# A change to a kernel

A Trainium2 kernel in raw Bass. Each change is traced through the code before it is run; then its result is given, and at the end why.

## The inputs

From the reference program:

~~~python
D_MODEL = 1024
BATCH = 1
SEQ = 256
DEPTH = 2
MIX_WIDTH = D_MODEL
HEAD_DIM = 64
DA_WIDTH = MIX_WIDTH // 2
DA_HEADS = DA_WIDTH // (2 * HEAD_DIM)
SB_WIDTH = MIX_WIDTH - DA_WIDTH
SB_HEADS = SB_WIDTH // HEAD_DIM
ROPE_DIM = HEAD_DIM // 4
ROPE_THETA = 500000.0
Q_BLOCK = 128
N_GROUPS = 4
EXPERTS_PER_GROUP = 8
N_EXPERTS = N_GROUPS * EXPERTS_PER_GROUP
TOP_K_IN_GROUP = 2
EXPERT_FF = D_MODEL // 4
RMS_EPS = 1e-6
PROJ_WIDTH = 3 * DA_WIDTH + 3 * SB_WIDTH
SPLITS = [DA_WIDTH, 2 * DA_WIDTH, 3 * DA_WIDTH, 3 * DA_WIDTH + SB_WIDTH, 3 * DA_WIDTH + 2 * SB_WIDTH]
kernel_name = 'hybrid_diffattn_stickbreak_hmoe'
_drawn_inputs = setup_inputs
def setup_inputs(seed: int = 0) -> dict:
    key = jax.random.key(seed)
    ks = jax.random.split(key, 20)
    L, D = DEPTH, D_MODEL
    f32 = jnp.float32
    def normal(k, shape, scale):
        return jax.random.normal(k, shape, f32) * scale
    def gain(k, shape):
        return 1.0 + 0.02 * jax.random.normal(k, shape, f32)
    return {
        'x': normal(ks[0], (BATCH, SEQ, D), 1.0),
        'norm1_g': gain(ks[1], (L, D)),
        'w_in': normal(ks[2], (L, D, PROJ_WIDTH), D ** -0.5),
        'q_norm_g': gain(ks[3], (L, HEAD_DIM)),
        'k_norm_g': gain(ks[4], (L, HEAD_DIM)),
        'lambda_q1': normal(ks[5], (L, HEAD_DIM), 0.1),
        'lambda_k1': normal(ks[6], (L, HEAD_DIM), 0.1),
        'lambda_q2': normal(ks[7], (L, HEAD_DIM), 0.1),
        'lambda_k2': normal(ks[8], (L, HEAD_DIM), 0.1),
        'da_out_g': gain(ks[9], (L, 2 * HEAD_DIM)),
        'sb_out_g': gain(ks[10], (L, HEAD_DIM)),
        'w_out': normal(ks[11], (L, MIX_WIDTH, D), MIX_WIDTH ** -0.5),
        'norm2_g': gain(ks[12], (L, D)),
        'w_router_group': normal(ks[13], (L, D, N_GROUPS), D ** -0.5),
        'b_router_group': normal(ks[14], (L, N_GROUPS), 0.01),
        'w_router_expert': normal(ks[15], (L, D, N_EXPERTS), D ** -0.5),
        'b_router_expert': normal(ks[16], (L, N_EXPERTS), 0.01),
        'w_gate': normal(ks[17], (L, N_EXPERTS, D, EXPERT_FF), D ** -0.5),
        'w_up': normal(ks[18], (L, N_EXPERTS, D, EXPERT_FF), D ** -0.5),
        'w_down': normal(ks[19], (L, N_EXPERTS, EXPERT_FF, D), EXPERT_FF ** -0.5),
    }
def setup_inputs(seed=0):
    import zlib
    import numpy as np
    out = dict(_drawn_inputs(seed))
    spreads = {}
    factors = {'da_out_g': 2.68,
     'b_router_group': 7.639,
     'b_router_expert': 9.212,
     'sb_out_g': 3.746,
     'norm2_g': 3.092}
    for name, (base, spread) in spreads.items():
        noise = np.random.default_rng([zlib.crc32(name.encode()), seed]).standard_normal(out[name].shape)
        drawn = base * np.exp(spread * noise) if base else spread * noise
        out[name] = jnp.asarray(drawn.astype(out[name].dtype))
    for name, factor in factors.items():
        out[name] = (out[name] * factor).astype(out[name].dtype)
    return out
~~~

## The kernel

This version passes the check below. Parts that the changes do not touch are left out, as marked.

~~~python
import math
from contextlib import ExitStack
import concourse.bass as bass
import numpy as np
from concourse import mybir
F32 = mybir.dt.float32
I32 = mybir.dt.int32
ALU = mybir.AluOpType
ACT = mybir.ActivationFunctionType
AX = mybir.AxisListType
P = 128
D = 1024
SEQ = 256
DEPTH = 2
TT = SEQ // P
KC = D // P
HD = 64
PAIRS = 4
HALF = D // 2
GROUPS, PER_GROUP, EXPERTS = 4, 8, 32
FF = D // 4
FC = FF // P
LANES = 4
SLOTS = P // LANES
ROUNDS = SEQ // SLOTS
SETS = EXPERTS // LANES
LATE = SETS - 2
ROPE = HD // 8
ROPE_THETA = 500000.0
EPS = 1e-6
SCALE = HD ** -0.5
NEG = -1e30
# ... lines 33 to 46 left out
PROJ_BANK = [(4, 5), (6, 7), (4, 5), (6, 7), (4, 5), (4, 5)]
QKT_BANK = [(0, 1), (2, 3), (2, 3), (0, 1)]
DAS_BANK = [(0, 1), (2, 3), (0, 1)]
DAT_BANK = [6, 7, 6]
SB_BANK = [0, 1, 6, 7, 2, 3]
DAO_BANK = [2, 3]
SBO_BANK = [4, 5]
OT_BANK = [(0, 1), (6, 7)]
OP_BANK = [(2, 4), (3, 5)]
SC_BANK = [(4, 5), (6, 7)]
C_ID, C_GE, C_LT, C_ONE, C_MQ, C_MS, C_IOTA, C_REV, C_OFF, C_COS, C_SIN, C_END = np.cumsum(
# ... lines 58 to 76 left out
def decoder(nc, const, x, norm1_g, w_in, q_norm_g, k_norm_g, lambda_q1, lambda_k1, lambda_q2, lambda_k2,
            da_out_g, sb_out_g, w_out, norm2_g, w_router_group, b_router_group, w_router_expert,
            b_router_expert, w_gate, w_up, w_down, out):
    with ExitStack() as ctx:
        def sb(name, shape, dt=F32):
            return ctx.enter_context(nc.sbuf_tensor(name, shape, dt))
        def sem(name):
            return ctx.enter_context(nc.semaphore(name))
        wbuf = sb("wbuf", [P, SLOTS_W * SLOT])
        x_sb = sb("x_sb", [P, TT, D])
        xn = sb("xn", [P, TT, D])
        hTbuf = sb("hTbuf", [P, KC * SEQ])
        qkT = sb("qkT", [P, 4 * PAIRS * SEQ])
# ... lines 90 to 96 stand in the diff
        dag = sb("dag", [P, 2 * HD])
# ... lines 98 to 104 stand in the diff
        dmax = sb("dmax", [P, 3, 8])
        dsum = sb("dsum", [P, 3, 8])
        oss = sb("oss", [P, TT, 24])
        lg = sb("lg", [P, TT, GROUPS + EXPERTS])
        rs = sb("rs", [P, 8, TT])
        r4 = sb("r4", [P, 4, TT, GROUPS])
        rg4 = sb("rg4", [P, 4, TT * GROUPS])
        em = sb("em", [P, TT, EXPERTS])
        ev = sb("ev", [P, TT, EXPERTS])
        oh1 = sb("oh1", [P, TT, EXPERTS])
        oh2 = sb("oh2", [P, TT, EXPERTS])
        asg = sb("asg", [P, TT + 1, EXPERTS])
        wgt = sb("wgt", [P, TT, EXPERTS + LANES])
        pos = sb("pos", [P, TT, EXPERTS + LANES])
        posg = sb("posg", [P, TT, LANES])
        wgg = sb("wgg", [P, TT, LANES])
        cntf = sb("cntf", [P, SETS])
# ... lines 122 to 129 left out
        tri_lt = cst[:, C_LT:C_ONE]
        ones = cst[:, C_ONE:C_MQ]
        def over(ap, n):
            return ap.unsqueeze(1).broadcast_to([P, n, ap.shape[1]])
        hT = hTbuf[:, :].rearrange("p (k t) -> p k t", k=KC)
# ... lines 135 to 167 left out
        ps = [ctx.enter_context(nc.psum_tensor(f"bank{i}", [P, HALF], F32)) for i in range(8)]
        first_half, more_half = slice(0, FF), slice(FF, 2 * FF)
        SELW_BANK, ACT_BANK = 6, 7
        FIRST_GU, MORE_GU = 2, 3
        FIRST_DN, MORE_DN = (4, 5), (2, 3)
        zeros_ready = sem("zeros_ready")
        ident_in, const_in = sem("ident_in"), sem("const_in")
        x_in = [sem(f"x_in{t}") for t in range(TT)]
        g1_in = [sem(f"g1_in{l}") for l in range(DEPTH)]
        gains_in = [sem(f"gains_in{l}") for l in range(DEPTH)]
        par_in = [sem(f"par_in{l}") for l in range(DEPTH)]
        block_in = [sem(f"block_in{i}") for i in range(IN_BLOCKS + 2)]
        block0_rest_in = sem("block0_rest_in")
        gu_in, dn_in = [sem(f"gu_in{p}") for p in range(2)], sem("dn_in")
        out_done = sem("out_done")
        norm_r = sem("norm_r")
        hT_ps, hT_d, hT_a = sem("hT_ps"), sem("hT_d"), sem("hT_a")
        proj_ps, proj_out, gu_used = sem("proj_ps"), sem("proj_out"), sem("gu_used")
        qk_ss, qk_r, qk_normed = sem("qk_ss"), sem("qk_r"), sem("qk_normed")
        qkT_ps, qkT_d, qkT_a = sem("qkT_ps"), sem("qkT_d"), sem("qkT_a")
        lam_dot, lam_exp = sem("lam_dot"), sem("lam_exp")
        da_ps, da_max, da_exp, da_mix = sem("da_ps"), sem("da_max"), sem("da_exp"), sem("da_mix")
        daT_ps, daT_out, o_ps = sem("daT_ps"), sem("daT_out"), sem("o_ps")
        sb_ps, sb_abs, sb_ln, sb_sp = sem("sb_ps"), sem("sb_abs"), sem("sb_ln"), sem("sb_sp")
        sb_cum, sb_arg, sb_a = sem("sb_cum"), sem("sb_arg"), sem("sb_a")
# ... lines 193 to 201 stand in the diff
        x_first, x_more, x_moe, x_done = sem("x_first"), sem("x_more"), sem("x_moe"), sem("x_done")
        dn_used = sem("dn_used")
        def bcast(v, n):
            return v.unsqueeze(0).broadcast_to([P, n])
        def gain1(l):
            return norm1_g[l].rearrange("(p k) -> p k", k=KC)
        def gains(l):
            yield qkg[:, 0, :], bcast(q_norm_g[l], HD)
            yield qkg[:, 1, :], bcast(k_norm_g[l], HD)
            for n, v in enumerate((lambda_q1, lambda_k1, lambda_q2, lambda_k2)):
                yield lamv[:, n, :], bcast(v[l], HD)
        N_GAINS = 6 * 16
# ... lines 214 to 226 stand in the diff
        def counter(eng, name):
            c = eng.alloc_register(name)
            eng.reg_mov(c, 0)
            return c
        def further_rounds(eng, most, begun, one):
            with eng.If(most > SLOTS):
# ... lines 233 to 236 left out
                eng.drain()
        block = ctx.enter_context(nc.Block())
        @block.sync
        def _(sp_):
            def load_half(l, i, half):
                w, c = (w_in, ORDER[i] * HALF) if i < IN_BLOCKS else (w_out, (i - IN_BLOCKS) * HALF)
                src = w[l, :, c:c + HALF].rearrange("(p k) c -> p k c" if i < IN_BLOCKS else "(k p) c -> p k c", p=P)
                sp_.dma_start(slot(BLOCK_SLOT[i][half]).rearrange("p (k c) -> p k c", c=HALF),
                              src[:, half * KC // 2:(half + 1) * KC // 2, :])\
                   .then_inc(block0_rest_in if i == 0 and half else block_in[i], 16)
# ... lines 247 to 250 left out
            def load_gate(l, g, j):
                at = GATE_SLOT[g % 2][j]
                sp_.dma_start(slot(at), w_gate_e[set_at[g] * LANES + (l * EXPERTS + j)]).then_inc(gu_in[g % 2], 16)
            def load_up(l, g, j):
                at = UP_SLOT[g % 2][j]
                sp_.dma_start(slot(at), w_up_e[set_at[g] * LANES + (l * EXPERTS + j)]).then_inc(gu_in[g % 2], 16)
            def load_down(l, g, j):
                sp_.dma_start(slot(DOWN_SLOT[j]), w_down_e[set_at[g] * LANES + (l * EXPERTS + j)]).then_inc(dn_in, 16)
# ... lines 259 to 294 left out
            def load_further_sets(l):
                sp_.wait_ge(routed, l + 1)
# ... lines 297 to 321 left out
            sp_.dma_start(x_sb[:, 0, :], x[0, 0:P, :]).then_inc(x_in[0], 16)
            sp_.dma_start(ident, const[:, C_ID:C_GE]).then_inc(ident_in, 16)
            sp_.dma_start(g1T[:, :], gain1(0)).then_inc(g1_in[0], 16)
            sp_.dma_start(x_sb[:, 1, :], x[0, P:2 * P, :]).then_inc(x_in[1], 16)
            for i in range(IN_BLOCKS):
                load_block(0, i)
                if i == 1:
                    sp_.dma_start(cst[:, C_GE:], const[:, C_GE:]).then_inc(const_in, 16)
                    for dst, src in gains(0):
                        sp_.dma_start(dst, src).then_inc(gains_in[0], 16)
                    for dst, src in params(0):
                        sp_.dma_start(dst, src).then_inc(par_in[0], 16)
# ... lines 334 to 340 left out
            sp_.dma_start(out[0].rearrange("(t p) d -> p t d", p=P), x_sb[:, :, :]).then_inc(out_done, 16)
            sp_.wait_ge(out_done, 16)
        @block.gpsimd
        def _(pool):
            for l in range(1, DEPTH):
                pool.wait_ge(routed, l)
                nc.gpsimd.dma_start(g1T[:, :], gain1(l)).then_inc(g1_in[l], 16)
                for dst, src in gains(l):
                    nc.gpsimd.dma_start(dst, src).then_inc(gains_in[l], 16)
                pool.wait_ge(x_done, l)
                for dst, src in params(l):
                    nc.gpsimd.dma_start(dst, src).then_inc(par_in[l], 16)
        @block.scalar
        def _(act):
            act.preload_act_table_set("natural_log_exp_and_others")
            def scales(out_ap, in_ap, width):
                nc.scalar.activation(out_ap, in_ap, ACT.Ln, bias=EPS, scale=1.0 / width)
                act.drain()
                return nc.scalar.activation(out_ap, out_ap, ACT.Exp, scale=-0.5)
            def norm(l, t):
                nc.scalar.activation(y, x_sb[:, t, :], ACT.Square, accum_out=ssq[:, t:t + 1])
# ... lines 362 to 367 stand in the diff
                    last = nc.scalar.activation(hT[:, 4 + k, t * P:(t + 1) * P], ps[2 * t + 1][:, k * P:(k + 1) * P],
                                                ACT.Copy, scale=gain[:, 4 + k:5 + k])
                last.then_inc(hT_a, 1)
            def proj_tile(l, i, t):
                act.wait_ge(proj_ps, l * 12 + tile_number(i, t))
                if i in (2, 3):
                    act.wait_ge(qkT_ps, l * 8 + 2 * (i - 2) + 2)
                dst = stage[:, i % 2, t, :] if i < 4 else v_sb[:, t, i - 4, :]
                nc.scalar.activation(dst, ps[PROJ_BANK[i][t]][:, :], ACT.Copy, scale=rstd[:, t:t + 1]).then_inc(proj_out, 1)
# ... lines 377 to 386 left out
            def softmax_exp(l, u):
# ... lines 388 to 390 left out
                for e in range(2):
                    for h in range(heads):
                        c = e * heads + h
                        s = s_da[:, u, e, h * keys:(h + 1) * keys]
                        last = nc.scalar.activation(s, s, ACT.Exp, bias=dmax[:, u, c:c + 1],
                                                    accum_out=dsum[:, u, c:c + 1])
                act.drain().then_inc(da_exp, 1)
            def softplus_ln(l, ws):
                for w in ws:
                    n = SB_ORDER.index(w)
                    act.wait_ge(sb_abs, l * 6 + n + 1)
                    nc.scalar.activation(sp[w], sp[w], ACT.Exp)
                act.drain()
                for w in ws:
                    nc.scalar.activation(sp[w], sp[w], ACT.Ln, bias=1.0).then_inc(sb_ln, 1)
            def daT_copy(l, u):
                act.wait_ge(daT_ps, l * 3 + u + 1)
                nc.scalar.copy(aT[u], ps[DAT_BANK[u]][:, :].rearrange("p (b c) -> p b c", b=4)).then_inc(daT_out, 1)
            def break_exp(l, w):
                act.wait_ge(sb_arg, l * 6 + SB_ORDER.index(w) + 1)
                nc.scalar.activation(zm[:, w, :], zm[:, w, :], ACT.Exp).then_inc(sb_a, 1)
            def oT_half(l, t):
                act.wait_ge(oT_ps, l * 4 + 2 * t + 2)
# ... lines 414 to 421 stand in the diff
            def gate(s, n, bank):
                act.wait_ge(s["gu_ps"], n)
                nc.scalar.activation(eg, ps[bank][:, 0:FF], ACT.Exp, scale=-1.0).then_inc(s["gate_exp"], 1)
            def y_copy(s, n, bank, dst):
                act.wait_ge(s["dn1_ps"], n)
                nc.scalar.copy(dst[:, HALF:], ps[bank][:, :]).then_inc(s["y_a"], 1)
            begun = counter(act, "act_begun")
            def expert_set(l, pair, parity):
# ... lines 430 to 442 left out
                act.wait_ge(routed, l + 1)
# ... lines 444 to 453 left out
            for l in range(DEPTH):
# ... lines 455 to 464 left out
                nc.scalar.activation(lams[:, 2:4], lams[:, 0:2], ACT.Exp).then_inc(lam_exp, 1)
# ... lines 466 to 492 left out
                for t in range(TT):
                    act.wait_ge(o_ps, l * TT + t + 1)
                    nc.scalar.activation(osq[:, 2 * t, :], ps[DAO_BANK[t]][:, :], ACT.Square)
                    nc.scalar.activation(osq[:, 2 * t + 1, :], ps[SBO_BANK[t]][:, :], ACT.Square)
                    act.drain().then_inc(o_sq, 1)
                    act.wait_ge(o_ss, l * TT + t + 1)
                    scales(oss[:, t, 12:16], oss[:, t, 0:4], 2 * HD)
                    scales(oss[:, t, 16:24], oss[:, t, 4:12], HD)
                    act.drain().then_inc(o_r, 1)
                    if t == 0:
                        proj_tile(l, 5, 1)
# ... lines 504 to 513 stand in the diff
                nc.scalar.activation(rs[:, 5, :], rs[:, 4, :], ACT.Exp).then_inc(rt_exp, 1)
                gather_copy(first, l * SETS + 1, hgT)
                weights_copy(first, l * SETS + 1, selwT2[0], first_half)
                with act.Fori(0, SETS // 2) as pair:
                    for parity in range(2):
                        expert_set(l, pair, parity)
        @block.vector
        def _(dve):
            V = nc.vector
            gap = dve.drain
            def hT_half(n, t, gain):
# ... lines 525 to 535 stand in the diff
                heads = rows.rearrange("p (h c) -> p h c", c=HD)
                dve.wait_ge(proj_out, l * 12 + 2 * i + 2)
                V.tensor_tensor(sq, rows, rows, ALU.mult)
                gap()
                V.tensor_reduce(hss[:, i * 16:i * 16 + 16], sq.rearrange("p (h c) -> p h c", c=HD),
                                AX.X, ALU.add).then_inc(qk_ss, 1)
                dve.wait_ge(qk_r, l * 2 + i + 1)
                V.tensor_tensor(heads, heads, hr[:, i * 16:i * 16 + 16].unsqueeze(2).broadcast_to([P, 16, HD]), ALU.mult)
                gap()
                V.tensor_tensor(heads, heads, over(qkg[:, i, :], 16), ALU.mult)
                gap()
                for t in range(TT):
                    h = b[:, t, :].rearrange("p (h c) -> p h c", c=HD)
                    first, second = h[:, :, 0:ROPE], h[:, :, ROPE:2 * ROPE]
                    cos = over(cst[:, C_COS + t * ROPE:C_COS + (t + 1) * ROPE], 8)
# ... lines 551 to 557 left out
                for t in range(TT):
# ... lines 559 to 561 left out
                    last = V.tensor_tensor(h[:, :, ROPE:2 * ROPE], part[2], part[3], ALU.add)
# ... lines 563 to 567 left out
            def da_scores(l, u):
# ... lines 569 to 577 left out
                V.tensor_reduce(dmax[:, u, 0:2 * heads], s_da[:, u].rearrange("p e (h c) -> p (e h) c", h=heads),
                                AX.X, ALU.max, negate=True).then_inc(da_max, 1)
# ... lines 580 to 596 left out
            def sb_scores(l, ws):
# ... lines 598 to 605 left out
                for w in ws:
                    V.scalar_tensor_tensor(sp[w], zm[:, w, :], -1.0, zm[:, w, :], ALU.mult, ALU.min).then_inc(sb_abs, 1)
            def sb_softplus(l, ws):
                for w in ws:
                    dve.wait_ge(sb_ln, l * 6 + SB_ORDER.index(w) + 1)
                    V.scalar_tensor_tensor(sp[w], zm[:, w, :], 0.0, sp[w], ALU.max, ALU.add).then_inc(sb_sp, 1)
            def sb_argument(l, w):
                dve.wait_ge(sb_cum, l * 6 + SB_ORDER.index(w) + 1)
                V.tensor_tensor(zm[:, w, :], zm[:, w, :], ps[SB_BANK[w]][:, :], ALU.subtract).then_inc(sb_arg, 1)
# ... lines 615 to 619 left out
            def select_slots(s, rank, sel):
# ... lines 621 to 624 left out
                gap().then_inc(s["sel_ready"], 1)
            def select_weights(s, weight, sel, selw):
# ... lines 627 to 630 left out
                gap().then_inc(s["selw_ready"], 1)
            def columns_of(g):
                kept = dve.value_load(which[0:1, bass.ds(SETS - g, 1)], min_val=int(BIG) - SETS + 1, max_val=int(BIG))
                return (int(BIG) - kept) * LANES
            def columns(at):
                for t in range(TT):
                    V.tensor_copy(posg[:, t, :], pos[:, t, bass.ds(at, LANES)])
                    V.tensor_copy(wgg[:, t, :], wgt[:, t, bass.ds(at, LANES)])
                gap()
            def select(s, r, sel, selw):
                if r is not None:
                    V.tensor_tensor(posg[:, :, :], posg[:, :, :],
                                    cst[:, bass.ds(r + C_OFF, 1)].unsqueeze(2).broadcast_to([P, TT, LANES]), ALU.subtract)
                    gap()
# ... lines 645 to 652 stand in the diff
                gap()
                V.reciprocal(rg, rg)
                gap()
                V.tensor_tensor(tg, ps[bank][:, 0:FF], rg, ALU.mult)
                gap()
                V.tensor_tensor(dst.rearrange("p (c f) -> p f c", c=FC),
                                ps[bank][:, FF:2 * FF].rearrange("p (f c) -> p f c", c=FC),
                                tg.rearrange("p (f c) -> p f c", c=FC), ALU.mult).then_inc(s["act_out"], 1)
            def act_copy(s, n, half, dst):
                dve.wait_ge(s["actT_ps"], n)
                V.tensor_copy(dst.rearrange("p c s -> p (c s)"), ps[ACT_BANK][:, half]).then_inc(s["actT_out"], 1)
            def y_copy(s, n, bank, dst):
                dve.wait_ge(s["dn0_ps"], n)
                V.tensor_copy(dst[:, 0:HALF], ps[bank][:, :]).then_inc(s["y_d"], 1)
            def into_x(s, n):
                for t in range(TT):
                    dve.wait_ge(s[f"sc{t}_ps"], n)
                    for h in range(2):
                        c = slice(h * HALF, (h + 1) * HALF)
                        last = V.tensor_tensor(x_sb[:, t, c], x_sb[:, t, c], ps[SC_BANK[t][h]][:, :], ALU.add)
                return last
            begun = counter(dve, "dve_begun")
            def expert_set(l, pair, parity):
# ... lines 676 to 688 left out
                def following():
                    columns(columns_of(g + 1))
                    dve.wait_ge(first["selwT_ps"], n)
# ... lines 692 to 719 left out
            V.memset(xn[:, 0, 0:P], 0.0).then_inc(zeros_ready, 1)
# ... lines 721 to 724 left out
            for l in range(DEPTH):
# ... lines 726 to 735 left out
                V.tensor_reduce(lams[:, 0:2], prod, AX.X, ALU.add).then_inc(lam_dot, 1)
# ... lines 737 to 752 left out
                sb_scores(l, (0, 1))
                sb_softplus(l, (4, 5))
                sb_scores(l, (2, 3))
                sb_softplus(l, (0, 1))
                sb_softplus(l, (2, 3))
# ... lines 758 to 763 stand in the diff
                    V.tensor_reduce(oss[:, t, 4:12], osq[:, 2 * t + 1, :].rearrange("p (h c) -> p h c", c=HD), AX.X, ALU.add)
                    gap().then_inc(o_ss, 1)
                    dve.wait_ge(o_r, l * TT + t + 1)
                    o_da = xn[:, t, 0:HALF].rearrange("p (h c) -> p h c", c=2 * HD)
                    o_sb = xn[:, t, HALF:].rearrange("p (h c) -> p h c", c=HD)
                    V.tensor_tensor(o_da, ps[DAO_BANK[t]][:, :].rearrange("p (h c) -> p h c", c=2 * HD),
                                    oss[:, t, 12:16].unsqueeze(2).broadcast_to([P, 4, 2 * HD]), ALU.mult)
                    V.tensor_tensor(o_sb, ps[SBO_BANK[t]][:, :].rearrange("p (h c) -> p h c", c=HD),
                                    oss[:, t, 16:24].unsqueeze(2).broadcast_to([P, 8, HD]), ALU.mult)
                    gap()
                    V.scalar_tensor_tensor(o_da, o_da, 1.0 - lam_init, over(dag[:, :], 4), ALU.mult, ALU.mult)
                    V.tensor_tensor(o_sb, o_sb, over(sbg[:, :], 8), ALU.mult)
                    gap().then_inc(o_ready, 1)
                    oT_half(l, t)
                for t in range(TT):
                    for h in range(2):
                        dve.wait_ge(oproj_ps, l * 4 + 2 * t + h + 1)
# ... lines 781 to 852 stand in the diff
                gap()
                for g in range(2):
                    V.tensor_copy(cnt[:, SETS - g:SETS - g + 1], cntf[:, g:g + 1])
                V.scalar_tensor_tensor(key, cntf[:, 2:], 2 * BIG, rev[:, 2:SETS], ALU.mult, ALU.add)
                V.tensor_tensor(rs[:, 6, :], rs[:, 3, :], rs[:, 5, :], ALU.mult)
                gap()
                for t in range(TT):
                    V.tensor_scalar(wgt[:, t, 0:EXPERTS], oh1[:, t, :], rs[:, 3, t:t + 1], None, ALU.mult)
                gap()
                for t in range(TT):
                    V.scalar_tensor_tensor(wgt[:, t, 0:EXPERTS], oh2[:, t, :], rs[:, 6, t:t + 1], wgt[:, t, 0:EXPERTS],
                                           ALU.mult, ALU.add)
                gap()
                select_weights(first, [wgt[:, t, 0:LANES] for t in range(TT)], sel, selw)
# ... lines 867 to 881 left out
                gap().then_inc(routed, 1)
# ... lines 883 to 888 left out
        def _(pe):
            MM, TR = nc.tensor.matmul, nc.tensor.transpose
            def transpose_x(t):
                for k in range(KC):
                    last = TR(ps[2 * t + k // 4][:, (k % 4) * P:(k % 4 + 1) * P], x_chunked[:, t, k, :], ident)
                    if k % 4 == 3:
                        last.then_inc(hT_ps, 1)
# ... lines 896 to 898 left out
            def proj_tile(l, i, t):
                if t == 0:
                    pe.wait_ge(block_in[i], (l + 1) * (16 if i == 0 else 32))
                if i == 0:
                    pe.wait_ge(hT_d, 2 * l * TT + t + 1)
                    pe.wait_ge(hT_a, 2 * l * TT + t + 1)
# ... lines 905 to 907 left out
                for k in range(KC):
                    if i == 0 and k == KC // 2:
                        pe.wait_ge(block0_rest_in, (l + 1) * 16)
                    last = MM(ps[PROJ_BANK[i][t]][:, :], hT[:, k, t * P:(t + 1) * P], block_rows(i, k),
                              start=(k == 0), stop=(k == KC - 1))
                last.then_inc(proj_ps, 1)
# ... lines 914 to 916 left out
            def transpose_qk(l, i):
# ... lines 918 to 921 left out
                if i == 0:
                    pe.wait_ge(hT_a, 2 * l * TT + TT)
                    pe.wait_ge(hT_d, 2 * l * TT + TT)
                if i >= 2:
                    pe.wait_ge(da_max, l * 3 + i)
                for t in range(TT):
                    for a in range(PAIRS):
                        last = TR(ps[QKT_BANK[i][t]][:, a * P:(a + 1) * P], stage[:, i % 2, t, a * P:(a + 1) * P], ident)
                    last.then_inc(qkT_ps, 1)
# ... lines 931 to 954 left out
            def da_transpose(l, u):
                pe.wait_ge(da_mix, l * 3 + u + 1)
                for b in range(4):
                    last = TR(ps[DAT_BANK[u]][:, b * P:(b + 1) * P], s_da[:, u, 0, b * P:(b + 1) * P], ident)
                last.then_inc(daT_ps, 1)
            def cumulate(l, w):
                pe.wait_ge(sb_sp, l * 6 + SB_ORDER.index(w) + 1)
                last = MM(ps[SB_BANK[w]][:, :], tri_ge, sp[w], start=True, stop=(w >= 4))
                if w < 4:
                    last = MM(ps[SB_BANK[w]][:, :].rearrange("p (h q) -> p h q", h=2)[:, :, P:], ones,
                       sp[4 + w % 2][:, (w // 2) * 2 * P:(w // 2 + 1) * 2 * P].rearrange("p (h q) -> p h q", h=2),
                       start=False, stop=True)
                last.then_inc(sb_cum, 1)
            def attend(l, t):
# ... lines 969 to 976 left out
                for hh in range(2 * PAIRS):
# ... lines 978 to 980 left out
                    last = MM(ps[SBO_BANK[t]][:, cols], early[:, t * P:(t + 1) * P], v_sb[:, 0, 1, cols],
                       start=True, stop=(t == 0))
                    if t == 1:
                        last = MM(ps[SBO_BANK[t]][:, cols], zm[:, 4 + e, a * P:(a + 1) * P], v_sb[:, 1, 1, cols],
                           start=False, stop=True)
                last.then_inc(o_ps, 1)
            def transpose_o(l, t):
                pe.wait_ge(o_ready, l * TT + t + 1)
                for k in range(KC):
                    last = TR(ps[OT_BANK[t][k // 4]][:, (k % 4) * P:(k % 4 + 1) * P], xn[:, t, k * P:(k + 1) * P], ident)
                    if k % 4 == 3:
                        last.then_inc(oT_ps, 1)
            def out_proj(l, t, h):
                pe.wait_ge(oT_d, l * TT + t + 1)
                pe.wait_ge(oT_a, l * TT + t + 1)
                i = IN_BLOCKS + h
                pe.wait_ge(block_in[i], (l + 1) * 32)
                for k in range(KC):
# ... lines 999 to 1028 stand in the diff
                    last = TR(ps[SELW_BANK][:, half.start + t * P:half.start + (t + 1) * P], selw[:, t, :], ident)
                last.then_inc(s["selwT_ps"], 1)
            halves = wbuf[:, :].rearrange("p (n k f) -> p n k f", k=KC, f=FF)
            def weights_in(l, pair, parity):
# ... lines 1033 to 1040 stand in the diff
                        MM(ps[bank][j * SLOTS:(j + 1) * SLOTS, :].rearrange("p (a f) -> p a f", a=2),
                           src[:, k, j * SLOTS:(j + 1) * SLOTS], halves[:, gate:up + (1 if step > 0 else -1):step, k, :],
                           start=(k == 0), stop=(k == KC - 1))
                pe.drain().then_inc(s["gu_ps"], 1)
            def transpose_act(s, n, half, src):
                pe.wait_ge(s["act_out"], n)
                for c in range(FC):
                    last = TR(ps[ACT_BANK][:, half.start + c * P:half.start + (c + 1) * P], src[:, c * P:(c + 1) * P], ident)
                last.then_inc(s["actT_ps"], 1)
            def down(s, n, banks, src):
                pe.wait_ge(s["actT_out"], n)
                at = [slot(DOWN_SLOT[j]) for j in range(LANES)]
                for h in range(2):
# ... lines 1054 to 1057 left out
                    pe.drain().then_inc(s[f"dn{h}_ps"], 1)
            def scatter(s, n, weights, src):
                pe.wait_ge(s["selwT_out"], n)
                pe.wait_ge(s["y_d"], n)
                for t in range(TT):
                    for h in range(2):
                        if t == 0 and h == 1:
                            pe.wait_ge(s["y_a"], n)
                        last = MM(ps[SC_BANK[t][h]][:, :], weights[:, t, :], src[:, h * HALF:(h + 1) * HALF], start=True, stop=True)
                    last.then_inc(s[f"sc{t}_ps"], 1)
            begun = counter(pe, "pe_begun")
            def expert_set(l, pair, parity):
                g = pe.snap(pair * 2 + parity)
                n = pe.snap(g + l * SETS + 1)
                def further(m, r):
# ... lines 1073 to 1075 left out
                    pe.wait_ge(first["selwT_out"], n)
                    transpose_weights(more, m, more_half, selw_more)
                    gate_up(more, m, MORE_GU, hgT_more, parity)
                    pe.wait_ge(more["selwT_out"], m)
# ... lines 1080 to 1085 left out
                def following():
                    gather(first, pe.snap(n + 1))
                    pe.wait_ge(x_moe, n)
                    pe.wait_ge(first["selwT_out"], n)
# ... lines 1090 to 1092 left out
                pe.wait_ge(routed, l + 1)
# ... lines 1094 to 1119 left out
            for l in range(DEPTH):
# ... lines 1121 to 1164 left out
                attend(l, 1)
                out_proj(l, 0, 0)
                transpose_o(l, 1)
                out_proj(l, 0, 1)
                out_proj(l, 1, 0)
# ... lines 1170 to 1182 stand in the diff
                    for parity in range(2):
                        expert_set(l, pair, parity)
NAMES = ["x", "norm1_g", "w_in", "q_norm_g", "k_norm_g", "lambda_q1", "lambda_k1", "lambda_q2", "lambda_k2",
         "da_out_g", "sb_out_g", "w_out", "norm2_g", "w_router_group", "b_router_group", "w_router_expert",
         "b_router_expert", "w_gate", "w_up", "w_down"]
def kernel(**inputs):
# ... lines 1189 to 1193 left out
    aps = [nc.dram_tensor(n, a.shape, mybir.dt.from_np(a.dtype), kind="ExternalInput").ap() for n, a in arrays.items()]
    out = nc.dram_tensor("out_0", (1, SEQ, D), F32, kind="ExternalOutput").ap()
    decoder(nc, *aps, out)
    return run_bass_kernel_spmd(nc, [arrays], core_ids=[0]).results[0]["out_0"]
~~~

## The check

Each version is built for the chip and then run in the instruction-level simulator with its race detector on. The run must end, and the outputs must be finite and agree with the reference within bounds. A version can fail by a data race, a semaphore race, a deadlock, NaN or inf, wrong values, a read of memory that it has not written, or a refusal by the build. The simulator fills memory that was never written with NaN and refuses most reads of bytes that still belong to an earlier tile. The race detector takes semaphore waits and drains, with what follows from them, as order. Queue order serves between TensorE's matmuls and transposes, except in the row-tile case below; on another engine it does not order a compute instruction's write after an earlier compute instruction's read, whatever the distance. It also counts as data races, when nothing orders them, two engines on one PSUM bank and 32-partition quadrant, reads included; two matmuls from different row tiles of one tiling mode into one bank and quadrant; and two Pool instructions in which different Q7 cores both read or both write the same 16 partitions, the cores being counted from each operand's start partition. A wait on an engine's compute instruction covers its earlier compute instructions. Most reads of SBUF or PSUM bytes last written under another tensor's name are refused, padding included.

## Change 1, to the kernel above

~~~diff
--- before.py
+++ after.py
@@ -90,7 +90,6 @@
         cst = sb("cst", [P, C_END])
         g1T = sb("g1T", [P, KC])
         g2T = sb("g2T", [P, KC])
-        g2 = sb("g2", [P, D])
         wr = sb("wr", [P, KC, GROUPS + EXPERTS])
         br = sb("br", [P, GROUPS + EXPERTS])
         qkg = sb("qkg", [P, 2, HD])
@@ -98,7 +97,7 @@
         sbg = sb("sbg", [P, HD])
         lamv = sb("lamv", [P, 4, HD])
         lams = sb("lams", [P, 4])
-        ssq = sb("ssq", [P, TT])
+        ssq = sb("ssq", [P, TT + 2])
         rstd = sb("rstd", [P, TT])
         hss = sb("hss", [P, 2 * 16])
         hr = sb("hr", [P, 2 * 16])
@@ -193,9 +192,11 @@
         o_sq, o_ss, o_r, o_ready = sem("o_sq"), sem("o_ss"), sem("o_r"), sem("o_ready")
         oT_ps, oT_d, oT_a = sem("oT_ps"), sem("oT_d"), sem("oT_a")
         oproj_ps, x_attn = sem("oproj_ps"), sem("x_attn")
-        lg_ps, rt_diff, rt_exp, rt_asg = sem("lg_ps"), sem("rt_diff"), sem("rt_exp"), sem("rt_asg")
-        pos_ps, routed = sem("pos_ps"), sem("routed")
-        STEPS = ["sel_ready", "selw_ready", "gathered", "selwT_ps", "hg_d", "hg_a", "selwT_out", "gu_ps", "gate_exp",
+        wr_scaled, xn_ready = sem("wr_scaled"), sem("xn_ready")
+        lg_ps, rt_diff, rt_exp = sem("lg_ps"), sem("rt_diff"), sem("rt_exp")
+        rt_first, rt_second, rt_total = sem("rt_first"), sem("rt_second"), sem("rt_total")
+        pos_ps, total_ps, routed = sem("pos_ps"), sem("total_ps"), sem("routed")
+        STEPS = ["sel_ready", "selw_ready", "gathered0", "gathered1", "selwT_ps", "hg_d", "hg_a", "selwT_out", "gu_ps", "gate_exp",
                  "act_out", "actT_ps", "actT_out", "dn0_ps", "dn1_ps", "y_d", "y_a", "sc0_ps", "sc1_ps"]
         first = {n: sem(n) for n in STEPS}
         more = {n: sem("more_" + n) for n in STEPS}
@@ -214,13 +215,12 @@
         def params(l):
             yield dag[:, :], bcast(da_out_g[l], 2 * HD)
             yield sbg[:, :], bcast(sb_out_g[l], HD)
-            yield g2[:, :], bcast(norm2_g[l], D)
             yield g2T[:, :], norm2_g[l].rearrange("(p k) -> p k", k=KC)
             yield wr[:, :, 0:GROUPS], w_router_group[l].rearrange("(p k) n -> p k n", k=KC)
             yield wr[:, :, GROUPS:], w_router_expert[l].rearrange("(p k) n -> p k n", k=KC)
             yield br[:, 0:GROUPS], bcast(b_router_group[l], GROUPS)
             yield br[:, GROUPS:], bcast(b_router_expert[l], EXPERTS)
-        N_PAR = 8 * 16
+        N_PAR = 7 * 16
         w_gate_e = w_gate.rearrange("l e (p k) f -> (l e) p (k f)", k=KC)
         w_up_e = w_up.rearrange("l e (p k) f -> (l e) p (k f)", k=KC)
         w_down_e = w_down.rearrange("l e (p c) d -> (l e) p (c d)", c=FC)
@@ -362,6 +362,27 @@
                 act.drain()
                 scales(rstd[:, t:t + 1], ssq[:, t:t + 1], D)
                 act.drain().then_inc(norm_r, 1)
+            def last_norm(l):
+                act.wait_ge(x_attn, l * 2 * TT + 3)
+                nc.scalar.activation(y[:, 0:HALF], x_sb[:, 1, 0:HALF], ACT.Square, accum_out=ssq[:, 2:3])
+                act.drain()
+                nc.scalar.activation(ssq[:, 3:4], ssq[:, 2:3], ACT.Copy, scale=1.0 / D, bias=EPS)
+                act.wait_ge(x_attn, l * 2 * TT + 4)
+                nc.scalar.activation(y[:, HALF:], x_sb[:, 1, HALF:], ACT.Square, accum_out=ssq[:, 1:2])
+                hT_plain(2 * l + 1, 1)
+                act.drain()
+                nc.scalar.activation(rstd[:, 1:2], ssq[:, 1:2], ACT.Ln, bias=ssq[:, 3:4], scale=1.0 / D)
+                act.drain()
+                nc.scalar.activation(rstd[:, 1:2], rstd[:, 1:2], ACT.Exp, scale=-0.5)
+                act.drain().then_inc(norm_r, 1)
+            def normed(t):
+                nc.scalar.activation(xn[:, t, :].rearrange("p (k c) -> p c k", k=KC),
+                                     x_sb[:, t, :].rearrange("p (c k) -> p c k", k=KC), ACT.Copy,
+                                     scale=rstd[:, t:t + 1]).then_inc(xn_ready, 1)
+            def hT_plain(n, t):
+                act.wait_ge(hT_ps, n * 2 * TT + 2 * t + 2)
+                nc.scalar.copy(hT[:, 4:8, t * P:(t + 1) * P],
+                               ps[2 * t + 1][:, :].rearrange("p (k c) -> p k c", k=4)).then_inc(hT_a, 1)
             def hT_half(n, t, gain):
                 act.wait_ge(hT_ps, n * 2 * TT + 2 * t + 2)
                 for k in range(4):
@@ -414,8 +435,11 @@
                 nc.scalar.copy(hT[:, 4:8, t * P:(t + 1) * P],
                                ps[OT_BANK[t][1]][:, :].rearrange("p (k c) -> p k c", k=4)).then_inc(oT_a, 1)
             def gather_copy(s, n, dst):
-                act.wait_ge(s["gathered"], n)
-                nc.scalar.copy(dst[:, 4:8, :], ps[1][:, :].rearrange("p (k s) -> p k s", k=4)).then_inc(s["hg_a"], 1)
+                act.wait_ge(s["gathered1"], n)
+                for k in range(4):
+                    last = nc.scalar.activation(dst[:, 4 + k, :], ps[1][:, k * P:(k + 1) * P], ACT.Copy,
+                                                scale=g2T[:, 4 + k:5 + k])
+                last.then_inc(s["hg_a"], 1)
             def weights_copy(s, n, dst, half):
                 act.wait_ge(s["selwT_ps"], n)
                 nc.scalar.copy(dst.rearrange("p t s -> p (t s)"), ps[SELW_BANK][:, half]).then_inc(s["selwT_out"], 1)
@@ -504,10 +528,12 @@
                         oT_half(l, 0)
                 oT_half(l, 1)
                 act.wait_ge(par_in[l], N_PAR)
-                for t in range(TT):
-                    act.wait_ge(x_attn, l * 2 * TT + 2 * (t + 1))
-                    norm(l, t)
-                    hT_half(2 * l + 1, t, g2T)
+                act.wait_ge(x_attn, l * 2 * TT + 2)
+                norm(l, 0)
+                normed(0)
+                hT_plain(2 * l + 1, 0)
+                last_norm(l)
+                normed(1)
                 act.wait_ge(rt_diff, 2 * l + 1)
                 nc.scalar.activation(r4[:, 1], r4[:, 0], ACT.Exp).then_inc(rt_exp, 1)
                 act.wait_ge(rt_diff, 2 * l + 2)
@@ -525,11 +551,10 @@
                 dve.wait_ge(hT_ps, n * 2 * TT + 2 * t + 1)
                 V.tensor_tensor(hT[:, 0:4, t * P:(t + 1) * P], ps[2 * t][:, :].rearrange("p (k c) -> p k c", k=4),
                                 gain[:, 0:4].unsqueeze(2).broadcast_to([P, 4, P]), ALU.mult).then_inc(hT_d, 1)
-            def normed(l, t):
-                dve.wait_ge(norm_r, 4 * l + 2 + t + 1)
-                V.scalar_tensor_tensor(xn[:, t, :].rearrange("p (k c) -> p c k", k=KC),
-                                       x_sb[:, t, :].rearrange("p (c k) -> p c k", k=KC), rstd[:, t:t + 1],
-                                       g2[:, :].rearrange("p (c k) -> p c k", k=KC), ALU.mult, ALU.mult)
+            def hT_plain(n, t):
+                dve.wait_ge(hT_ps, n * 2 * TT + 2 * t + 1)
+                V.tensor_copy(hT[:, 0:4, t * P:(t + 1) * P],
+                              ps[2 * t][:, :].rearrange("p (k c) -> p k c", k=4)).then_inc(hT_d, 1)
             def qk_norm(l, i):
                 b = stage[:, i, :, :]
                 rows = b.rearrange("p t c -> p (t c)")
@@ -645,8 +670,9 @@
                 select_slots(s, [posg[:, t, :] for t in range(TT)], sel)
                 select_weights(s, [wgg[:, t, :] for t in range(TT)], sel, selw)
             def gather_copy(s, n, dst):
-                dve.wait_ge(s["gathered"], n)
-                V.tensor_copy(dst[:, 0:4, :], ps[0][:, :].rearrange("p (k s) -> p k s", k=4)).then_inc(s["hg_d"], 1)
+                dve.wait_ge(s["gathered0"], n)
+                V.tensor_tensor(dst[:, 0:4, :], ps[0][:, :].rearrange("p (k s) -> p k s", k=4),
+                                g2T[:, 0:4].unsqueeze(2).broadcast_to([P, 4, P]), ALU.mult).then_inc(s["hg_d"], 1)
             def activate(s, n, bank, dst):
                 dve.wait_ge(s["gate_exp"], n)
                 V.tensor_scalar(rg, eg, 1.0, None, ALU.add)
@@ -758,6 +784,8 @@
                 for w in SB_ORDER:
                     sb_argument(l, w)
                 dve.wait_ge(par_in[l], N_PAR)
+                V.tensor_tensor(wr[:, :, :], wr[:, :, :], g2T[:, :].unsqueeze(2).broadcast_to([P, KC, GROUPS + EXPERTS]),
+                                ALU.mult).then_inc(wr_scaled, 1)
                 for t in range(TT):
                     dve.wait_ge(o_sq, l * TT + t + 1)
                     V.tensor_reduce(oss[:, t, 0:4], osq[:, 2 * t, :].rearrange("p (h c) -> p h c", c=2 * HD), AX.X, ALU.add)
@@ -781,72 +809,72 @@
                         c = slice(h * HALF, (h + 1) * HALF)
                         V.tensor_tensor(x_sb[:, t, c], x_sb[:, t, c], ps[OP_BANK[t][h]][:, :], ALU.add).then_inc(x_attn, 1)
                         if t == 1 and h == 0:
-                            hT_half(2 * l + 1, 0, g2T)
-                            normed(l, 0)
-                hT_half(2 * l + 1, 1, g2T)
-                normed(l, 1)
-                dve.wait_ge(lg_ps, l + 1)
-                for t in range(TT):
+                            hT_plain(2 * l + 1, 0)
+                hT_plain(2 * l + 1, 1)
+                for t in range(TT):
+                    dve.wait_ge(norm_r, 4 * l + 2 + t + 1)
+                    dve.wait_ge(lg_ps, l * TT + t + 1)
                     V.scalar_tensor_tensor(lg[:, t, :], ps[4][:, t * 64:t * 64 + GROUPS + EXPERTS], rstd[:, t:t + 1],
                                            br[:, :], ALU.mult, ALU.add)
                 gap()
-                gl = lg[:, :, 0:GROUPS]
-                el = em[:, :, :].rearrange("p t (g e) -> p (t g) e", g=GROUPS)
-                first_e, second_e, rest_e = [b[:, :, :].rearrange("p t (g e) -> p (t g) e", g=GROUPS) for b in (oh1, oh2, ev)]
-                group = r4[:, 2]
-                group_flat = group.rearrange("p t g -> p (t g)")
+                def grouped(ap):
+                    return ap.rearrange("p t (g e) -> p t g e", g=GROUPS)
+                def each(ap, n):
+                    return ap.unsqueeze(3).broadcast_to([P, TT, GROUPS, n])
+                def wide(ap, n):
+                    return ap.unsqueeze(2).broadcast_to([P, TT, n])
+                gl, el = lg[:, :, 0:GROUPS], grouped(lg[:, :, GROUPS:])
+                group, others = r4[:, 2], r4[:, 3]
+                best, first_at = [rg4[:, n, :].rearrange("p (t g) -> p t g", t=TT) for n in (0, 1)]
                 rev = cst[:, C_REV:C_OFF]
-                def each(ap, n):
-                    return ap.unsqueeze(2).broadcast_to([P, ap.shape[1], n])
-                V.tensor_copy(em[:, :, :], lg[:, :, GROUPS:])
                 V.tensor_reduce(rs[:, 0, :], gl, AX.X, ALU.max)
-                gap()
-                V.tensor_reduce(rg4[:, 0, :], el, AX.X, ALU.max)
-                V.tensor_tensor(r4[:, 0], gl, each(rs[:, 0, :], GROUPS), ALU.subtract).then_inc(rt_diff, 1)
-                V.tensor_tensor(group, gl, each(rs[:, 0, :], GROUPS), ALU.is_equal)
-                gap()
-                V.tensor_tensor(first_e, el, each(rg4[:, 0, :], PER_GROUP), ALU.is_equal)
-                V.tensor_tensor(group, group, over(rev[:, 0:GROUPS], TT), ALU.mult)
-                gap()
-                V.tensor_tensor(first_e, first_e, over(rev[:, 0:PER_GROUP], TT * GROUPS), ALU.mult)
+                V.tensor_reduce(best, el, AX.X, ALU.max)
+                gap()
+                for t in range(TT):
+                    V.scalar_tensor_tensor(group[:, t, :], gl[:, t, :], rs[:, 0, t:t + 1], rev[:, 0:GROUPS],
+                                           ALU.is_equal, ALU.mult)
+                V.tensor_tensor(grouped(oh1[:, :, :]), el, each(best, PER_GROUP), ALU.is_equal)
+                gap()
                 V.tensor_reduce(rs[:, 7, :], group, AX.X, ALU.max)
-                gap()
-                V.tensor_reduce(rg4[:, 1, :], first_e, AX.X, ALU.max)
-                V.tensor_tensor(group, group, each(rs[:, 7, :], GROUPS), ALU.is_equal)
-                gap()
-                V.tensor_tensor(first_e, first_e, each(rg4[:, 1, :], PER_GROUP), ALU.is_equal)
-                gap()
-                V.scalar_tensor_tensor(rest_e, first_e, 3 * NEG, el, ALU.mult, ALU.add)
-                gap()
-                V.tensor_reduce(rg4[:, 2, :], rest_e, AX.X, ALU.max)
-                gap()
-                V.tensor_tensor(second_e, rest_e, each(rg4[:, 2, :], PER_GROUP), ALU.is_equal)
-                V.tensor_tensor(rg4[:, 3, :], rg4[:, 2, :], rg4[:, 0, :], ALU.subtract)
-                gap()
-                V.tensor_tensor(second_e, second_e, over(rev[:, 0:PER_GROUP], TT * GROUPS), ALU.mult)
-                V.tensor_tensor(r4[:, 3], rg4[:, 3, :].rearrange("p (t g) -> p t g", t=TT), group, ALU.mult)
-                V.tensor_tensor(first_e, first_e, each(group_flat, PER_GROUP), ALU.mult)
-                gap()
-                V.tensor_reduce(rg4[:, 1, :], second_e, AX.X, ALU.max)
-                V.tensor_reduce(rs[:, 4, :], r4[:, 3], AX.X, ALU.add).then_inc(rt_diff, 1)
-                gap()
-                V.tensor_tensor(second_e, second_e, each(rg4[:, 1, :], PER_GROUP), ALU.is_equal)
-                gap()
-                V.tensor_tensor(second_e, second_e, each(group_flat, PER_GROUP), ALU.mult)
-                gap()
+                V.tensor_tensor(oh1[:, :, :].rearrange("p t (g e) -> p (t g) e", g=GROUPS),
+                                oh1[:, :, :].rearrange("p t (g e) -> p (t g) e", g=GROUPS),
+                                over(rev[:, 0:PER_GROUP], TT * GROUPS), ALU.mult)
+                V.tensor_tensor(r4[:, 0], gl, wide(rs[:, 0, :], GROUPS), ALU.subtract).then_inc(rt_diff, 1)
+                gap()
+                V.tensor_tensor(others, group, wide(rs[:, 7, :], GROUPS), ALU.not_equal)
+                V.tensor_reduce(first_at, grouped(oh1[:, :, :]), AX.X, ALU.max)
+                gap()
+                V.scalar_tensor_tensor(grouped(em[:, :, :]), each(others, PER_GROUP), NEG, el, ALU.mult, ALU.add)
+                V.tensor_tensor(grouped(oh1[:, :, :]), grouped(oh1[:, :, :]), each(first_at, PER_GROUP), ALU.is_equal)
+                V.tensor_tensor(group, group, wide(rs[:, 7, :], GROUPS), ALU.is_equal)
+                gap()
+                V.scalar_tensor_tensor(ev[:, :, :], oh1[:, :, :], 3 * NEG, em[:, :, :], ALU.mult, ALU.add)
+                V.tensor_tensor(grouped(oh1[:, :, :]), grouped(oh1[:, :, :]), each(group, PER_GROUP), ALU.mult)
+                gap().then_inc(rt_first, 1)
+                V.tensor_reduce(rs[:, 2, :], ev[:, :, :], AX.X, ALU.max)
+                V.tensor_reduce(rs[:, 1, :], em[:, :, :], AX.X, ALU.max)
+                gap()
+                for t in range(TT):
+                    V.scalar_tensor_tensor(oh2[:, t, :], ev[:, t, :], rs[:, 2, t:t + 1], rev, ALU.is_equal, ALU.mult)
+                V.tensor_tensor(rs[:, 4, :], rs[:, 2, :], rs[:, 1, :], ALU.subtract).then_inc(rt_diff, 1)
+                gap()
+                V.tensor_reduce(rs[:, 7, :], oh2[:, :, :], AX.X, ALU.max)
+                gap()
+                V.tensor_tensor(oh2[:, :, :], oh2[:, :, :], wide(rs[:, 7, :], EXPERTS), ALU.is_equal)
+                gap().then_inc(rt_second, 1)
                 V.tensor_tensor(asg[:, 0:TT, :], oh1[:, :, :], oh2[:, :, :], ALU.add)
-                gap().then_inc(rt_asg, 1)
-                V.tensor_tensor(asg[:, TT, :], asg[:, 0, :], asg[:, 1, :], ALU.add).then_inc(rt_asg, 1)
                 dve.wait_ge(rt_exp, 2 * l + 2)
                 V.tensor_reduce(rs[:, 3, :], r4[:, 1], AX.X, ALU.add)
                 V.tensor_scalar(rs[:, 6, :], rs[:, 5, :], 1.0, None, ALU.add)
                 gap()
+                V.tensor_tensor(asg[:, TT, :], asg[:, 0, :], asg[:, 1, :], ALU.add).then_inc(rt_total, 1)
                 V.tensor_tensor(rs[:, 3, :], rs[:, 3, :], rs[:, 6, :], ALU.mult)
                 dve.wait_ge(pos_ps, l + 1)
                 V.scalar_tensor_tensor(pos[:, :, 0:EXPERTS], ps[5][:, 0:2 * EXPERTS].rearrange("p (t e) -> p t e", t=TT), 1.0,
                                        asg[:, 0:TT, :], ALU.add, ALU.mult)
                 gap()
                 select_slots(first, [pos[:, t, 0:LANES] for t in range(TT)], sel)
+                dve.wait_ge(total_ps, l + 1)
                 V.tensor_reduce(cntf[:, :], ps[5][:, 2 * EXPERTS:3 * EXPERTS].rearrange("p (g j) -> p g j", j=LANES),
                                 AX.X, ALU.max)
                 V.reciprocal(rs[:, 3, :], rs[:, 3, :])
@@ -999,30 +1027,34 @@
                     last = MM(ps[OP_BANK[t][h]][:, :], hT[:, k, t * P:(t + 1) * P], block_rows(i, k),
                               start=(k == 0), stop=(k == KC - 1))
                 last.then_inc(oproj_ps, 1)
-            def router(l, t):
-                pe.wait_ge(hT_d, (2 * l + 1) * TT + t + 1)
-                pe.wait_ge(hT_a, (2 * l + 1) * TT + t + 1)
-                for k in range(KC):
+            def router(l, t, half):
+                pe.wait_ge(hT_a if half else hT_d, (2 * l + 1) * TT + t + 1)
+                for k in range(half * KC // 2, (half + 1) * KC // 2):
                     last = MM(ps[4][:, t * 64:t * 64 + GROUPS + EXPERTS], hT[:, k, t * P:(t + 1) * P], wr[:, k, :],
                               start=(k == 0), stop=(k == KC - 1))
-                if t == TT - 1:
+                if half:
                     last.then_inc(lg_ps, 1)
             def keep_clock(n, operand=ident):
                 for _ in range(n):
                     MM(ps[7][:, 0:P], operand, operand, start=True, stop=True)
             def ranks(l):
-                pe.wait_ge(rt_asg, 2 * l + 1)
-                MM(ps[5][:, 0:TT * EXPERTS], tri_lt, asg[:, 0:TT, :], start=True, stop=False)
-                MM(ps[5][:, EXPERTS:2 * EXPERTS], ones, asg[:, 0, :], start=False, stop=True)
-                pe.wait_ge(rt_asg, 2 * l + 2)
-                MM(ps[5][:, 2 * EXPERTS:3 * EXPERTS], ones, asg[:, TT, :], start=True, stop=True).then_inc(pos_ps, 1)
+                pe.wait_ge(rt_first, l + 1)
+                MM(ps[5][:, 0:TT * EXPERTS], tri_lt, oh1[:, :, :], start=True, stop=False)
+                MM(ps[5][:, EXPERTS:2 * EXPERTS], ones, oh1[:, 0, :], start=False, stop=False)
+                pe.wait_ge(rt_second, l + 1)
+                MM(ps[5][:, 0:TT * EXPERTS], tri_lt, oh2[:, :, :], start=False, stop=False)
+                MM(ps[5][:, EXPERTS:2 * EXPERTS], ones, oh2[:, 0, :], start=False, stop=True).then_inc(pos_ps, 1)
+                pe.wait_ge(rt_total, l + 1)
+                MM(ps[5][:, 2 * EXPERTS:3 * EXPERTS], ones, asg[:, TT, :], start=True, stop=True).then_inc(total_ps, 1)
             def gather(s, n, sel=sel):
                 pe.wait_ge(s["sel_ready"], n)
                 for k in range(KC):
                     for t in range(TT):
                         last = MM(ps[k // 4][:, (k % 4) * P:(k % 4 + 1) * P], xn[:, t, k * P:(k + 1) * P], sel[:, t, :],
                                   start=(t == 0), stop=(t == TT - 1))
-                last.then_inc(s["gathered"], 1)
+                    if k == KC // 2 - 1:
+                        last.then_inc(s["gathered0"], 1)
+                last.then_inc(s["gathered1"], 1)
             def transpose_weights(s, n, half, selw=selw):
                 pe.wait_ge(s["selw_ready"], n)
                 for t in range(TT):
@@ -1033,8 +1065,9 @@
                 pe.wait_ge(gu_in[parity], pair * 128 + (l * SETS // 2 + 1) * 128)
             def gate_up(s, n, bank, src, parity):
                 pe.wait_ge(s["hg_d"], n)
-                pe.wait_ge(s["hg_a"], n)
                 for k in range(KC):
+                    if k == KC // 2:
+                        pe.wait_ge(s["hg_a"], n)
                     for j in range(LANES):
                         gate, up = GATE_SLOT[parity][j], UP_SLOT[parity][j]
                         step = up - gate
@@ -1170,13 +1203,17 @@
                 pe.wait_ge(x_attn, l * 2 * TT + 2)
                 transpose_x(0)
                 out_proj(l, 1, 1)
+                pe.wait_ge(wr_scaled, l + 1)
+                router(l, 0, 0)
                 pe.wait_ge(x_attn, l * 2 * TT + 4)
                 transpose_x(1)
-                router(l, 0)
-                router(l, 1)
+                router(l, 0, 1)
+                router(l, 1, 0)
+                router(l, 1, 1)
                 keep_clock(12)
                 ranks(l)
                 keep_clock(4)
+                pe.wait_ge(xn_ready, (l + 1) * TT)
                 gather(first, l * SETS + 1)
                 transpose_weights(first, l * SETS + 1, first_half)
                 with pe.Fori(0, SETS // 2) as pair:
~~~

### Trace

1. The diff, in order.
- Tensors: `g2` goes. `ssq` grows from [P,2] to [P,4].
- Semaphores: `rt_asg` goes. `wr_scaled`, `xn_ready`, `rt_first`, `rt_second`, `rt_total` and `total_ps` come. `gathered` splits into `gathered0` and `gathered1`.
- `params`: one DMA fewer; `N_PAR` is 7*16.
- ACT: `last_norm`, `normed`, `hT_plain`; `gather_copy` scales by `g2T`.
- DVE: `hT_plain` replaces the gained half; `wr` is scaled by `g2T`; routing is rewritten on `oh1`, `oh2`, `em`, `ev`, `rs`, `rg4`, `r4`.
- PE: `router` by halves into bank 4; `ranks` into bank 5 in five matmuls; `gather` into banks 0 and 1 with two increments; `gate_up` waits `hg_a` at k=4.

2. Does the parameter count agree? `params` now yields dag, sbg, g2T, two wr pieces and two br pieces: 7 DMAs, 112, equal to `N_PAR = 7 * 16`. ACT and DVE both wait for `par_in[l]` in full, one semaphore per layer.

3. Is `wr` ordered between its load, its scaling and its reading? DVE multiplies it after `dve.wait_ge(par_in[l], N_PAR)` and increments `wr_scaled`. PE runs `pe.wait_ge(wr_scaled, l + 1)` before `router(l, 0, 0)`. The scaling is in place, element by element. The layer 1 reload follows `pool.wait_ge(x_done, l)`, after the layer's experts. The order holds on the printed lines.

4. Can the new waits form a cycle in layer 0?
- PE waits `x_attn` 2, runs `transpose_x(0)` and `out_proj(l,1,1)`, then `router(l,0,0)` waits `hT_d` for t=0.
- DVE gives that `hT_d` after its third `x_attn`, which needs only `out_proj(l,1,0)`, already issued.
- DVE's fourth `x_attn` needs `out_proj(l,1,1)`, which stands before the router on PE.
- ACT does `norm(l,0)`, `normed(0)`, `hT_plain(1,0)`, then `last_norm` waits `x_attn` 3 and 4, then `hT_ps` for t=1, given by `transpose_x(1)`.
- `router(l,0,1)` waits `hT_a`, which ACT gave at `hT_plain(1,0)`.

Every increment stands ahead of its waiter; there is no cycle here.

5. Do the transposes and the first router half overwrite banks in use? Output projection banks are `OP_BANK = [(2, 4), (3, 5)]`. Bank 4 held projection (0,1), which DVE finished reading at `x_attn` 2. Banks 2 and 3 are written by `transpose_x(1)` after `x_attn` 4. So the first router writes to bank 4 find no reader.

6. What of the accumulation bits in bank 4? `router(0,0)` starts columns 0:36 at k=0, and `router(0,1)` ends that group at k=7. Only then does `router(1,0)` start columns 64:100. The Trainium skill's PSUM page says a start clears written-bits over the whole bank on its quadrants, but not data, and the group at 0:36 is already complete. The values survive.

7. When does DVE read bank 4? The old code waited once, `dve.wait_ge(lg_ps, l + 1)`, with the increment only at t = TT-1. Now the increment is under `if half:`, hence once per t, and DVE runs `dve.wait_ge(lg_ps, l * TT + t + 1)`. For l=0, t=0 the threshold is 1, met at the end of `router(0,0,1)`. DVE then reads `ps[4][:, 0:36]` on all 128 partitions. The next PE work is `router(0,1,0)` and `router(0,1,1)`: eight matmuls into `ps[4][:, 64:100]`, the same bank and the same four quadrants.

8. Does any other wait separate that read from those writes? `router(l,1,0)` waits `hT_d >= (2*0+1)*2+2 = 4`, incremented by DVE's `hT_plain(1,1)`, which stands before the read in DVE order. `router(l,1,1)` waits `hT_a >= 4`, from ACT's `hT_plain(1,1)` inside `last_norm`. Neither follows the DVE read. On the DVE side the read also waits `norm_r >= 3`, which ACT's `norm(l,0)` gives; that comes long before `router(1,*)`. Nothing makes PE wait for the read, and nothing makes the t=0 read wait for the second tile's matmuls. The PSUM page states that a TensorE write and a VectorE read of one bank and quadrant collide even at disjoint columns, and the check counts that as a data race. The two accesses are therefore unordered: a finding.

9. Is `ranks` sound in bank 5? Accumulation first: oh1 with tri_lt starts columns 0:64, the other three add, and the sum over `oh1 + oh2` equals the old one over `asg`. `rt_first` follows a gap after the last write of `oh1`, and `rt_second` one after `oh2`. The values hold. Then `pos_ps` is incremented on the fourth matmul, before the total's matmul into `ps[5][:, 64:96]`.

10. Who orders that fifth matmul against DVE's read of positions? PE waits `rt_total`, incremented by `V.tensor_tensor(asg[:, TT, :], ...)`. Later in DVE order come `dve.wait_ge(pos_ps, l + 1)` and the read of `ps[5][:, 0:2 * EXPERTS]`. PE may write bank 5 as soon as `rt_total` is 1 and the fourth matmul is issued; DVE may read as soon as `pos_ps` is 1. `total_ps` is waited on only after that read, before `cntf`. So a second unordered pair stands, on bank 5, of the same kind as in step 8.

11. `gather` by halves: k=0..3 fill bank 0 and then `gathered0`; k=4..7 fill bank 1 and then `gathered1`. DVE reads only `ps[0]` while PE writes `ps[1]`, and ACT reads `ps[1]` after `gathered1`. Different banks run clean by the PSUM page. `gate_up` reads chunks 0 to 3 after `hg_d` and the rest after `hg_a`, which matches the halves.

12. `xn`: ACT writes it in `normed`, and PE waits `xn_ready >= 2` before the first gather. The last earlier readers are the transposes of o, whose `oT_ps` ACT waited for in `oT_half`. `rstd[:, 0:1]` and `rstd[:, 1:2]` reach their readers behind drains, and DVE reads them behind `norm_r`.

13. `last_norm` arithmetic: `ssq[:, 3:4]` becomes ssq2/D + EPS, and the Ln's scale 1/D with that bias gives the log of the whole mean plus EPS. The drain after `hT_plain` covers both operands. The other new operands on DVE are SBUF views with at most three free dimensions, and only one PSUM input appears per instruction.

14. Weighing. The build and the values show no printed fault, and the waits progress. Two bank conflicts remain. The one met first is bank 4 in layer 0, DVE's t=0 logits read against `router(0,1,0)` and `router(0,1,1)`; the bank 5 pair comes after it. Both lack any order on any schedule, so a detector that works from semaphore order should report the conflict whatever the timing. The forecast is a data race on PSUM.

Verdict before the run: it fails with a data race (chance of passing: 4 in 100).

### Result

The version failed with a data race.

~~~text
PsumBankConflict: PSUM bank conflict (core 0): DVE READ(bank4) and the earlier PE WRITE(bank4) both use PSUM bank 4, partitions 0-31, and nothing orders them: the earlier instruction is PE instruction #322 and engine DVE is only synchronized with PE instructions through #314.
Prior Instruction I-3633 :  PE Matmult out=[dt.float32@bank4_set+64:[[512, 128], [1, 36]]] in=[dt.float32@wr_set+252:[[288, 128], [1, 36]], dt.float32@hTbuf_set+1920:[[2048, 128], [1, 128]]] start_tensor_calc=False stop_tensor_calc=True tile_size=(128, 128) tile_position=(0, 0)  update:S[lg_ps]++1
Current Instruction I-1781 : DVE TensorScalarPtr wait:S[lg_ps]>=1 out=[dt.float32@lg_set:[[72, 128], [1, 36]]] in=[dt.float32@bank4_set:[[512, 128], [1, 36]], dt.float32@rstd_set:[[2, 128], [1, 1]], dt.float32@br_set:[[36, 128], [1, 36]]] op0=AluOpType.mult reverse0=False op1=AluOpType.add reverse1=False apply_transpose=False is_tensor_scalar_addr=False is_scalar_tensor_tensor=True is_tensor_tensor_scan=False negate_second_output=False 
~~~

## Trying a fix

Steps 7 and 8 found it: DVE I-1781 waits `lg_ps>=1`, covering PE only through #314, while #322, tile 1's columns at `bank4_set+64`, shares bank 4. Tile 1 needs another bank. Step 10's bank 5 pair needs the same; `oh1` also lacks a drain between `ev`'s read and its masking.

~~~diff
--- before.py
+++ after.py
@@ -815,5 +815,5 @@
                     dve.wait_ge(norm_r, 4 * l + 2 + t + 1)
                     dve.wait_ge(lg_ps, l * TT + t + 1)
-                    V.scalar_tensor_tensor(lg[:, t, :], ps[4][:, t * 64:t * 64 + GROUPS + EXPERTS], rstd[:, t:t + 1],
+                    V.scalar_tensor_tensor(lg[:, t, :], ps[4 + t][:, t * 64:t * 64 + GROUPS + EXPERTS], rstd[:, t:t + 1],
                                            br[:, :], ALU.mult, ALU.add)
                 gap()
@@ -850,4 +850,5 @@
                 gap()
                 V.scalar_tensor_tensor(ev[:, :, :], oh1[:, :, :], 3 * NEG, em[:, :, :], ALU.mult, ALU.add)
+                gap()
                 V.tensor_tensor(grouped(oh1[:, :, :]), grouped(oh1[:, :, :]), each(group, PER_GROUP), ALU.mult)
                 gap().then_inc(rt_first, 1)
@@ -876,5 +877,5 @@
                 select_slots(first, [pos[:, t, 0:LANES] for t in range(TT)], sel)
                 dve.wait_ge(total_ps, l + 1)
-                V.tensor_reduce(cntf[:, :], ps[5][:, 2 * EXPERTS:3 * EXPERTS].rearrange("p (g j) -> p g j", j=LANES),
+                V.tensor_reduce(cntf[:, :], ps[4][:, 2 * EXPERTS:3 * EXPERTS].rearrange("p (g j) -> p g j", j=LANES),
                                 AX.X, ALU.max)
                 V.reciprocal(rs[:, 3, :], rs[:, 3, :])
@@ -1031,5 +1032,5 @@
                 pe.wait_ge(hT_a if half else hT_d, (2 * l + 1) * TT + t + 1)
                 for k in range(half * KC // 2, (half + 1) * KC // 2):
-                    last = MM(ps[4][:, t * 64:t * 64 + GROUPS + EXPERTS], hT[:, k, t * P:(t + 1) * P], wr[:, k, :],
+                    last = MM(ps[4 + t][:, t * 64:t * 64 + GROUPS + EXPERTS], hT[:, k, t * P:(t + 1) * P], wr[:, k, :],
                               start=(k == 0), stop=(k == KC - 1))
                 if half:
@@ -1046,5 +1047,5 @@
                 MM(ps[5][:, EXPERTS:2 * EXPERTS], ones, oh2[:, 0, :], start=False, stop=True).then_inc(pos_ps, 1)
                 pe.wait_ge(rt_total, l + 1)
-                MM(ps[5][:, 2 * EXPERTS:3 * EXPERTS], ones, asg[:, TT, :], start=True, stop=True).then_inc(total_ps, 1)
+                MM(ps[4][:, 2 * EXPERTS:3 * EXPERTS], ones, asg[:, TT, :], start=True, stop=True).then_inc(total_ps, 1)
             def gather(s, n, sel=sel):
                 pe.wait_ge(s["sel_ready"], n)
~~~

Tile 1 enters bank 5 only after `x_attn` 4, and `ranks` reuses that bank after `rt_first`. The total enters bank 4, whose logits were read before `rt_first`; positions stay alone in bank 5. The added drain orders `ev`'s read before the write of `oh1`. No count changes. The remaining risk is a second fault in left-out lines, such as a bank 4 user before `routed`; the printed order makes a pass likely. Chance of passing: 84 in 100.

The patched version passed the check.

The pass confirms the forecast for the simulator; the patched version was not run on a chip. It cures the fault and keeps the per-tile logits read and the early position read, each beside PE's later matmuls. The moved total and the `gap()` after `ev` came in the same run as the logits' move, so no run tested either alone. No run reported a race on `oh1`: the failing run stopped at the logits read, which stands before these lines, and the patched version has the drain. By the check's rule queue order on DVE does not order the masking's write of `oh1` after the read that makes `ev`.

## Why change 1 failed

The rule is stated in the check and the message: two engines on one PSUM bank and quadrant, unordered, conflict even at disjoint columns. Before the change one increment at `t == TT - 1` and `dve.wait_ge(lg_ps, l + 1)` put every router matmul before both logits reads. In bank 5, `pos_ps` was incremented on the total's matmul, the last one, so the position read came after it too.

A run on a chip can be harmed: by the Trainium skill's PSUM page, a VectorE read overlapping a TensorE write there raises `PSUM_COLLISION` and mostly returns wrong data. Whether these two overlap in time is not run.

The trace in hindsight. The trace's forecast was right. Steps 7 and 8 decided it: the pair and the threshold 1 agree with the message, and the threshold 4 with the code; the message does not show it. One phrase is false: step 13's "The other new operands on DVE are SBUF views", since the new `hT_plain` reads `ps[2 * t][:, :]`; its count of one PSUM input holds. Step 3's reload order leans on where `x_done` is incremented, which is left out. Step 10's second fault, the total's matmul into bank 5 against DVE's position read, follows from the code, but the run stopped before it; the patched version does not have it, since the total goes to `ps[4][:, 2 * EXPERTS:3 * EXPERTS]`. The trace missed a third pair: in change 1 the masking writes `oh1` right after the instruction that makes `ev` reads it, with no `gap()` between them. Step 9 looks only at the gap after that write, and step 14 counts only the two bank conflicts. The passing run answers for the simulator the doubts on waits and values in steps 4 and 9. It does not test step 6, since its tiles no longer share bank 4; the kernel before the change, which passed, ran the same two groups one after the other in that bank.

To carry over. When one completion increment is split into one per tile so that a reader can start earlier, check whether the later tiles still write the PSUM bank and quadrants being read: disjoint columns do not separate two engines.
